# A change to a kernel

A Trainium2 kernel in Tile. Each change is traced through the code before it is run; then its result is given, and at the end why.

## The inputs

From the reference program:

~~~python
D_MODEL = 1024
BATCH = 1
SEQ = 512
DEPTH = 1
ATT_HEADS = 16
ATT_KV_HEADS = 2
ATT_HEAD_DIM = 64
WINDOW = 128
ATT_BLOCK = 128
SSD_EXPAND = 2
SSD_D_INNER = SSD_EXPAND * D_MODEL
SSD_HEAD_DIM = 64
SSD_HEADS = SSD_D_INNER // SSD_HEAD_DIM
SSD_GROUPS = 4
SSD_STATE = 128
SSD_CONV = 4
SSD_CHUNK = 128
FFN_HIDDEN = -(-8 * D_MODEL // (3 * 256)) * 256
LN_EPS = 1e-5
RMS_EPS = 1e-5
DEEPNORM_ALPHA = (2 * DEPTH) ** 0.25
DEEPNORM_BETA = (8 * DEPTH) ** -0.25
Q_DIM = ATT_HEADS * ATT_HEAD_DIM
KV_DIM = ATT_KV_HEADS * ATT_HEAD_DIM
BC_DIM = SSD_GROUPS * SSD_STATE
CONV_DIM = SSD_D_INNER + 2 * BC_DIM
IN_SIZES = (Q_DIM, KV_DIM, KV_DIM, SSD_D_INNER, SSD_D_INNER, BC_DIM, BC_DIM, SSD_HEADS, 2 * D_MODEL)
IN_DIM = sum(IN_SIZES)
kernel_name = 'hybrid_ssd_swa_sink_alibi_deepnorm'
~~~

The reference program's inputs, by name, type and shape:

~~~text
x: float32 [1, 512, 1024]
ln_in_g: float32 [1024]
ln_in_b: float32 [1024]
w_in: float32 [1, 1024, 8480]
conv_w: float32 [1, 4, 3072]
conv_b: float32 [1, 3072]
dt_bias: float32 [1, 32]
a_log: float32 [1, 32]
d_skip: float32 [1, 32]
ssd_norm_w: float32 [1, 2048]
att_sinks: float32 [1, 16]
w_ssd_out: float32 [1, 2048, 1024]
w_att_out: float32 [1, 1024, 1024]
w_mix_out: float32 [1, 1024, 1024]
ln_mix_g: float32 [1, 1024]
ln_mix_b: float32 [1, 1024]
w_ffn_gate: float32 [1, 1024, 2816]
w_ffn_up: float32 [1, 1024, 2816]
w_ffn_down: float32 [1, 2816, 1024]
ln_ffn_g: float32 [1, 1024]
ln_ffn_b: float32 [1, 1024]
~~~

## The kernel

This version passes the check below.

~~~python
from contextlib import ExitStack
import numpy as np
import concourse.bass as bass
import concourse.tile as tile
from concourse import mybir
from concourse.masks import make_identity
from concourse._compat import with_exitstack
F32 = mybir.dt.float32
F32R = mybir.dt.float32r
I32 = mybir.dt.int32
AF = mybir.ActivationFunctionType
ALU = mybir.AluOpType
AX = mybir.AxisListType
P = 128
S = 512
D = 1024
NT = S // P
KD = D // P
NQ = 8
NG = 4
NH = 32
NF = 22
EPS = 1e-5
ALPHA = 2.0 ** 0.25
BIG = 1e30
RAW = 4
F_ATT = (2.0, 2.0, 2.0, 4.0, 2.5)
F_SSD = ((6.0, 6.0, 6.0), (6.0, 6.0, 6.0), (6.0, 6.0, 6.0), (5.0, 5.0, 5.0))
F_END = (12.0, 3.0)
U_K, U_V, U_Q = 0, 1, 2
U_XBC = 10
U_Z = 34
U_GA = 50
U_GB = 58
U_YB = 66
U_YA = 74
U_MIX = 90
U_FG = 98
U_FU = 120
U_FD = 142
N_UNITS = 164
C_CW = 0
C_CB = 96
C_DS = 120
C_NW = 136
C_DTB = 152
C_LN = 153
N_COLS = 201
@with_exitstack
def kernel_body(
    ctx: ExitStack,
    tc: tile.TileContext,
    x: bass.AP,
    wall: bass.AP,
    wdt: bass.AP,
    pcol: bass.AP,
    a_log: bass.AP,
    sinks: bass.AP,
    ln_in: bass.AP,
    ln_mix: bass.AP,
    ln_ffn: bass.AP,
    out: bass.AP,
):
    nc = tc.nc
    ctx.enter_context(tc.manual_schedule(engines={mybir.EngineType.PE}))
    PSUM = bass.MemoryType.PSUM
    def pool(name, bufs=1, **kw):
        return tc.tile_pool(name=name, bufs=bufs, reuse_waits="tile", **kw)
    const = ctx.enter_context(pool("const"))
    wp = ctx.enter_context(pool("wp"))
    dram = ctx.enter_context(tc.tile_pool(name="dram", bufs=1, space=bass.MemoryType.DRAM))
    ident = const.tile([P, P], F32, name="ident")
    make_identity(nc, ident)
    tri = const.tile([P, P], F32, name="tri")
    nc.gpsimd.memset(tri, 1.0)
    nc.gpsimd.affine_select(
        out=tri, in_=tri, pattern=[[1, P]], compare_op=ALU.is_ge, fill=0.0,
        base=0, channel_multiplier=-1,
    )
    ones = const.tile([P, P], F32, name="ones")
    nc.gpsimd.memset(ones, 1.0)
    eps_t = const.tile([P, 1], F32, name="eps_t")
    nc.gpsimd.memset(eps_t, EPS)
    pc = const.tile([P, N_COLS], F32, name="pc")
    al_b = const.tile([P, NH], F32, name="al_b")
    snk = const.tile([P, 16], F32, name="snk")
    nsnk = const.tile([P, 16], F32, name="nsnk")
    class Units:
        def __init__(self, order, ahead, slots):
            self.order, self.ahead, self.slots = order, ahead, slots
            self.raws, self.split, self.nload, self.nsplit, self.pos = {}, {}, 0, 0, 0
        def load(self, upto):
            while self.nload < min(upto, len(self.order)):
                w = wp.tile([P, D], F32, name="w_raw", tag="w_raw", bufs=RAW)
                nc.sync.dma_start(out=w, in_=wall[self.order[self.nload]])
                self.raws[self.nload] = w
                self.nload += 1
        def prepare(self, upto, eng=None):
            while self.nsplit < min(upto, len(self.order)):
                self.load(self.nsplit + RAW)
                w = self.raws.pop(self.nsplit)
                pl, tag, bufs = self.slots(self.order[self.nsplit])
                hi = pl.tile([P, D], F32R, name="w_hi", tag=tag + "h", bufs=bufs)
                lo = pl.tile([P, D], F32R, name="w_lo", tag=tag + "l", bufs=bufs)
                nc.scalar.copy(out=hi, in_=w)
                (eng or nc.vector).tensor_sub(out=lo, in0=w, in1=hi.bitcast(F32))
                self.split[self.nsplit] = (hi, lo)
                self.nsplit += 1
        def next(self, unit, kt=KD, ahead=None):
            assert self.order[self.pos] == unit, (self.pos, self.order[self.pos], unit)
            self.prepare(self.pos + (self.ahead if ahead is None else ahead))
            hi, lo = self.split.pop(self.pos)
            self.pos += 1
            return tuple(a.rearrange("p (k n) -> p k n", k=kt) for a in (hi, lo))
    def mm3(ps, lhs, rhs, start, stop):
        (lh, ll), (rh, rl) = lhs, rhs
        nc.tensor.matmul(ps, lh, rh, start=start, stop=False)
        nc.tensor.matmul(ps, lh, rl, start=False, stop=False)
        nc.tensor.matmul(ps, ll, rh, start=False, stop=stop)
    class Filler:
        def __init__(self):
            self.q, self.done, self.owed = [], set(), 0.0
        def add(self, name, gen):
            self.q.append((name, gen))
        def step(self):
            while self.q:
                name, gen = self.q[0]
                try:
                    next(gen)
                    return True
                except StopIteration:
                    self.q.pop(0)
                    self.done.add(name)
            return False
        def fill(self, us):
            self.owed += us / 0.65
            while self.owed >= 1.0 and self.step():
                self.owed -= 1.0
            self.owed = min(self.owed, 1.0)
        def need(self, name):
            while name not in self.done:
                if not self.step():
                    assert name in self.done, name
                self.owed -= 1.0
    def ln_stats(pl, src):
        st = pl.tile([P, 2, 6], F32, name="ln_st", tag="ln_st", bufs=2)
        for i in range(2):
            nc.vector.bn_stats(out=st[:, i], in_=src[:, i * 512:(i + 1) * 512])
        mv = pl.tile([P, 2], F32, name="ln_mv", tag="ln_mv", bufs=3)
        nc.vector.bn_aggr(out=mv, in_=st)
        rs = pl.tile([P, 1], F32, name="ln_rs", tag="ln_rs", bufs=3)
        nc.scalar.activation(rs, mv[:, 1:2], AF.Sqrt, bias=eps_t, scale=1.0)
        return mv[:, 0:1], rs
    def normalize(src, mean, rs):
        nc.vector.tensor_scalar(
            out=src, in0=src, scalar1=mean, scalar2=rs, op0=ALU.subtract, op1=ALU.mult)
    def affine(src, dst, gb):
        nc.gpsimd.tensor_mul(dst, src, gb[:, 0])
        nc.gpsimd.tensor_add(dst, dst, gb[:, 1])
    def load_gb(gb, ap):
        nc.sync.dma_start(out=gb, in_=ap.unsqueeze(0).broadcast_to([P, 2, D]))
    def transposed_k(pp, f, srcs, k, ln, hi, lo, lo_eng):
        n = len(srcs) * P
        ps = pp.tile([P, n], F32, name="ps_tr", tag="ax")
        for i, t in enumerate(srcs):
            nc.tensor.transpose(ps[:, i * P:(i + 1) * P], t[:, k * P:(k + 1) * P], ident)
        g = pc[:, C_LN + 16 * ln + k:C_LN + 16 * ln + k + 1]
        b = pc[:, C_LN + 16 * ln + 8 + k:C_LN + 16 * ln + 8 + k + 1]
        nc.scalar.activation(hi, ps, AF.Identity, bias=b, scale=g)
        nc.vector.tensor_scalar(out=f, in0=ps, scalar1=g, scalar2=b, op0=ALU.mult, op1=ALU.add)
        lo_eng.tensor_sub(out=lo, in0=f, in1=hi.bitcast(F32))
    def split_to(hi, lo, src):
        nc.scalar.copy(out=hi, in_=src)
        nc.vector.tensor_sub(out=lo, in0=src, in1=hi.bitcast(F32))
    h_d = dram.tile([S, D], F32, name="h_d")
    a_d = dram.tile([P, P], F32, name="a_d")
    e_d = dram.tile([P, P], F32, name="e_d")
    def xbc(g):
        return [U_XBC + 16 + g, U_XBC + 20 + g] + [U_XBC + 4 * g + t for t in range(4)]
    x0 = xbc(0)
    order = [U_K, U_V, U_Q, U_Q + 1, U_Q + 2]
    for t in range(3, NQ):
        order += [x0.pop(0), U_Q + t]
    order += x0
    order += [U_GB + f for f in range(KD)]
    order += [U_YB + f for f in range(KD)]
    for g in range(NG):
        if g + 1 < NG:
            order += xbc(g + 1)
        order += [U_Z + 4 * g + t for t in range(4)]
        if g > 0:
            order += [U_YA + 4 * (g - 1) + i for i in range(4)]
    order += [U_GA, U_GA + 1, U_GA + 2, U_GA + 3, U_YA + 12, U_YA + 13,
              U_GA + 4, U_GA + 5, U_YA + 14, U_GA + 6, U_GA + 7, U_YA + 15]
    units = Units(order, 3, lambda u: (wp, "w_", 3))
    p1 = ctx.enter_context(ExitStack())
    ph1 = p1.enter_context(pool("ph1"))
    psA = p1.enter_context(tc.tile_pool(name="psA", bufs=3, space=PSUM))
    psX = p1.enter_context(tc.tile_pool(name="psX", bufs=5, space=PSUM))
    hT_hi = ph1.tile([P, KD, S], F32R, name="hT_hi")
    hT_lo = ph1.tile([P, KD, S], F32R, name="hT_lo")
    x_sb = ph1.tile([P, NT, D], F32, name="x_sb", tag="tB")
    filler = Filler()
    fill, need = filler.fill, filler.need
    def axt(shape, name):
        return psX.tile(shape, F32, name=name, tag="ax")
    def acc_tile(name):
        return psA.tile([P, S], F32, name=name, tag="mm")
    def product(unit, a_hi, a_lo, evac):
        ps = acc_tile("ps_mm")
        hi, lo = units.next(unit)
        for k in range(KD):
            mm3(ps, (hi[:, k], lo[:, k]), (a_hi[:, k], a_lo[:, k]), k == 0, k == KD - 1)
            if k == KD - 1:
                evac(ps)
            yield
    def cols(t):
        return t.rearrange("p (g j c t) -> p g j c t", g=NG, j=2, c=NT)
    dtv = const.tile([P, P], F32, name="dtv")
    dec = const.tile([P, P], F32, name="dec")
    cdec = const.tile([P, P], F32, name="cdec")
    nac = const.tile([P, P], F32, name="nac")
    def dt_chain(w, ps):
        dtr = w[0:NH, 0:S]
        xd, ee, ss, s2, pl, dA, acT, eT, ea = (w[:, (4 + i) * P:(5 + i) * P] for i in range(9))
        ea = ea[:, 0:NH]
        nc.scalar.activation(dtr, ps[0:NH], AF.Identity, bias=pc[0:NH, C_DTB:C_DTB + 1], scale=1.0)
        yield
        pst = axt([P, NT, NH], "ps_dtT")
        for c in range(NT):
            nc.tensor.transpose(pst[:, c], dtr[:, c * P:(c + 1) * P], ident[0:NH, 0:NH])
        xd5 = cols(xd)
        pst5 = pst.rearrange("p c (g t j) -> p g j c t", g=NG, t=4)
        for g in range(NG):
            nc.vector.tensor_copy(xd5[:, g], pst5[:, g])
        nc.vector.scalar_tensor_tensor(out=ee, in0=xd, scalar=-1.0, in1=xd, op0=ALU.mult, op1=ALU.min)
        nc.scalar.activation(ee, ee, AF.Exp)
        nc.vector.tensor_scalar_add(ss, ee, 2.0)
        nc.vector.reciprocal(ss, ss)
        nc.vector.tensor_mul(ss, ss, ee)
        nc.vector.tensor_mul(s2, ss, ss)
        nc.vector.tensor_scalar_mul(pl, s2, 1.0 / 17.0)
        for n in range(7, 0, -1):
            nc.vector.scalar_tensor_tensor(
                out=pl, in0=pl, scalar=1.0 / (2 * n + 1), in1=s2, op0=ALU.add, op1=ALU.mult)
        nc.vector.scalar_tensor_tensor(out=pl, in0=pl, scalar=1.0, in1=ss, op0=ALU.add, op1=ALU.mult)
        nc.vector.tensor_scalar_max(xd, xd, 0.0)
        nc.vector.scalar_tensor_tensor(out=dtv, in0=pl, scalar=2.0, in1=xd, op0=ALU.mult, op1=ALU.add)
        nc.scalar.activation(ea, al_b, AF.Exp)
        ea5 = ea.rearrange("p (g t j) -> p g j t", g=NG, t=4)
        dA5, dt5 = cols(dA), cols(dtv)
        for g in range(NG):
            for j in range(2):
                nc.vector.scalar_tensor_tensor(
                    out=dA5[:, g, j], in0=dt5[:, g, j], scalar=-1.0,
                    in1=ea5[:, g, j].unsqueeze(1).broadcast_to([P, NT, 4]), op0=ALU.mult, op1=ALU.mult)
        yield
        ps1 = axt([P, P], "ps_ac")
        nc.tensor.matmul(ps1, tri, dA, start=True, stop=True)
        ps2 = axt([P, P], "ps_tot")
        nc.tensor.matmul(ps2, ones, dA, start=True, stop=True)
        ps3 = axt([P, P], "ps_acT")
        nc.tensor.matmul(ps3, dA, tri, start=True, stop=True)
        nc.vector.tensor_scalar_mul(nac, ps1, -1.0)
        nc.scalar.activation(cdec, ps2, AF.Exp)
        nc.vector.tensor_add(dec, ps2, nac)
        nc.scalar.activation(dec, dec, AF.Exp)
        nc.vector.tensor_copy(acT, ps3)
        nc.scalar.activation(eT, ps3, AF.Exp)
        nc.gpsimd.dma_start(out=a_d, in_=acT)
        nc.gpsimd.dma_start(out=e_d, in_=eT)
        yield
    xbc_t = {}
    def g_xbc(g, i):
        if i < 2:
            unit_i = 16 + 4 * i + g
            dst = ph1.tile([P, S], F32, name="bc_f", tag="bc", bufs=4)
        else:
            unit_i = 4 * g + i - 2
            dst = ph1.tile([P, S], F32, name="xs_f", tag="xs", bufs=8)
        xbc_t[g, i] = dst
        def evac(ps):
            acc = ph1.tile([P, S], F32, name="cacc", tag="cacc", bufs=2)
            cw = C_CW + 4 * unit_i
            nc.scalar.activation(
                acc, ps, AF.Identity, bias=pc[:, C_CB + unit_i:C_CB + unit_i + 1], scale=pc[:, cw + 3:cw + 4])
            for d in range(1, 4):
                nc.vector.scalar_tensor_tensor(
                    out=acc[:, d:], in0=ps[:, :S - d], scalar=pc[:, cw + 3 - d:cw + 4 - d],
                    in1=acc[:, d:], op0=ALU.mult, op1=ALU.add)
            nc.scalar.activation(dst, acc, AF.Silu)
        yield from product(U_XBC + unit_i, hT_hi, hT_lo, evac)
    at_stack = ExitStack()
    at = at_stack.enter_context(pool("att", side="right"))
    ln_t = at.tile([P, 4, D], F32, name="ln_t", tag="attT_lo")
    wdt_sb = at.tile([P, KD, NH], F32, name="wdt_sb")
    wdt_hi = at.tile([P, KD, NH], F32R, name="wdt_hi")
    wdt_lo = at.tile([P, KD, NH], F32R, name="wdt_lo")
    kd = [at.tile([P, S], F32, name=f"kd{i}") for i in range(2)]
    vT = at.tile([P, S], F32, name="vT")
    v_sb = at.tile([P, NT, P], F32, name="v_sb")
    q_t = {}
    def evac_q(t, ps):
        q_t[t] = at.tile([P, S], F32, name="q_f", tag="q_f", bufs=3)
        nc.scalar.mul(out=q_t[t], in_=ps, mul=0.125)
    def g_q(t):
        yield from product(U_Q + t, hT_hi, hT_lo, lambda ps: evac_q(t, ps))
    def g_gb(f):
        yield from product(
            U_GB + f, hT_hi, hT_lo, lambda ps: nc.scalar.activation(tB[:, f], ps, AF.Sigmoid))
    def g_yb(f):
        yield from product(
            U_YB + f, attT_hi, attT_lo,
            lambda ps: nc.vector.tensor_tensor(out=tB[:, f], in0=tB[:, f], in1=ps, op=ALU.mult))
    def scores(t):
        kv, q = t // 4, q_t[t]
        bp = at.tile([P, 2, 2 * P], F32, name="bp", tag="bp", bufs=2)
        for j in range(2):
            nc.vector.tensor_scalar_mul(bp[:, j], relm, -(2.0 ** (-0.5 * (2 * t + j + 1))))
        sc = at.tile([P, 2, 7, P], F32, name="sc", tag="sc", bufs=2)
        for j in range(2):
            js = slice(64 * j, 64 * j + 64)
            for half in range(2):
                ps = axt([P, 2, 2 * P], "ps_sc")
                for i in range(2):
                    n = 2 * half + i
                    k0 = max(n - 1, 0) * P
                    k1 = (n + 1) * P
                    nc.tensor.matmul(
                        ps[:, i, 2 * P - (k1 - k0):], q[js, n * P:(n + 1) * P], kd[kv][js, k0:k1],
                        start=True, stop=True)
                if half == 0:
                    nc.vector.tensor_tensor(out=sc[:, j, 0], in0=ps[:, 0, P:], in1=bp[:, j, P:], op=ALU.add)
                    nc.vector.tensor_tensor(
                        out=sc[:, j, 1:3].rearrange("p b k -> p (b k)"),
                        in0=ps[:, 1], in1=bp[:, j], op=ALU.add)
                else:
                    nc.vector.tensor_tensor(
                        out=sc[:, j, 3:7].rearrange("p (n b) k -> p n (b k)", n=2),
                        in0=ps, in1=bp[:, j].unsqueeze(1).broadcast_to([P, 2, 2 * P]), op=ALU.add)
            if j == 0:
                yield
        nm = at.tile([P, 2, NT], F32, name="nm", tag="nm", bufs=2)
        nc.vector.tensor_reduce(out=nm[:, :, 0:1], in_=sc[:, :, 0:1], op=ALU.max, axis=AX.X, negate=True)
        for j in range(2):
            nc.vector.tensor_reduce(
                out=nm[:, j, 1:4], in_=sc[:, j, 1:7].rearrange("p (n b) k -> p n (b k)", n=3),
                op=ALU.max, axis=AX.X, negate=True)
        sk = slice(2 * t, 2 * t + 2)
        nc.vector.tensor_tensor(
            out=nm, in0=nm, in1=nsnk[:, sk].unsqueeze(2).broadcast_to([P, 2, NT]), op=ALU.min)
        es = at.tile([P, 2, NT], F32, name="es", tag="es", bufs=2)
        nc.vector.tensor_tensor(
            out=es, in0=nm, in1=snk[:, sk].unsqueeze(2).broadcast_to([P, 2, NT]), op=ALU.add)
        nc.scalar.activation(es, es, AF.Exp)
        sm = at.tile([P, 2, NT], F32, name="sm", tag="sm", bufs=2)
        for j in range(2):
            for n in range(NT):
                a = sc[:, j, max(2 * n - 1, 0):2 * n + 1]
                nc.scalar.activation(
                    a, a, AF.Exp, bias=nm[:, j, n:n + 1], scale=1.0, accum_out=sm[:, j, n:n + 1])
        nc.vector.tensor_add(sm, sm, es)
        nc.vector.reciprocal(sm, sm)
        for j in range(2):
            nc.vector.tensor_scalar_mul(sc[:, j, 0], sc[:, j, 0], sm[:, j, 0:1])
            a = sc[:, j, 1:7].rearrange("p (n b) k -> p n (b k)", n=3)
            nc.gpsimd.tensor_tensor(
                out=a, in0=a, in1=sm[:, j, 1:4].unsqueeze(2).broadcast_to([P, 3, 2 * P]), op=ALU.mult)
        att_p[t] = sc
        yield
    att_p = {}
    def weighted_values(t):
        kv, sc = t // 4, att_p.pop(t)
        pT = at.tile([P, 2, 7, P], F32, name="pT", tag="pT", bufs=1)
        for j in range(2):
            for b0, b1 in ((0, 4), (4, 7)):
                ps = axt([P, 4, P], "ps_pt")
                for b in range(b0, b1):
                    nc.tensor.transpose(ps[:, b - b0], sc[:, j, b], ident)
                if b0 == 0:
                    nc.scalar.copy(out=pT[:, j, b0:b1], in_=ps[:, 0:b1 - b0])
                else:
                    nc.vector.tensor_copy(pT[:, j, b0:b1], ps[:, 0:b1 - b0])
            yield
        ps = axt([P, S], "ps_o")
        for n in (0, 2, 1, 3):
            w = min(2, NT - n)
            for j in range(2):
                nc.tensor.matmul(
                    ps[64 * j:64 * j + 64, n * P:(n + w) * P], v_sb[:, n, kv * 64:kv * 64 + 64],
                    pT[:, j, 2 * n:2 * n + w].rearrange("p b k -> p (b k)"),
                    start=(n == 0), stop=(n == NT - 1))
        split_to(attT_hi[:, t], attT_lo[:, t], ps)
        yield
    x0 = [(0, i) for i in range(6)]
    filler.add("q1", g_q(1))
    filler.add("q2", g_q(2))
    for t in range(3, NQ):
        filler.add(("x",) + x0[0], g_xbc(*x0.pop(0)))
        filler.add(f"q{t}", g_q(t))
    filler.add("x0", g_xbc(*x0.pop(0)))
    for f in range(KD):
        filler.add("gb", g_gb(f))
    for ti in range(NT):
        nc.sync.dma_start(out=x_sb[:, ti], in_=x[ti * P:(ti + 1) * P])
    nc.sync.dma_start(out=wdt_sb, in_=wdt)
    nc.sync.dma_start(out=pc, in_=pcol)
    units.load(3)
    gb1 = ln_t[:, 0:2]
    load_gb(gb1, ln_in)
    w = [(wdt_hi, wdt_lo)]
    ps = [axt([P, S], "ps_dt")] + [acc_tile("ps_mm") for _ in range(3)]
    ps[0] = ps[0][0:NH]
    f_t = at.tile([P, 3, S], F32, name="f_t", tag="sc", bufs=2)
    x_t = [x_sb[:, ti] for ti in range(NT)]
    def hT_tile(k):
        transposed_k(psX, f_t[:, k % 3], x_t, k, 0, hT_hi[:, k], hT_lo[:, k], nc.vector)
    with tc.manual_schedule(engines={mybir.EngineType.DVE, mybir.EngineType.Activation}):
        st = {0: ln_stats(at, x_t[0])}
        for ti in range(NT):
            if ti + 1 < NT:
                st[ti + 1] = ln_stats(at, x_t[ti + 1])
            else:
                split_to(wdt_hi, wdt_lo, wdt_sb)
            mv, rs = st[ti]
            nc.vector.reciprocal(rs, rs)
            normalize(x_t[ti], mv, rs)
        units.prepare(1)
        hT_tile(0)
        units.prepare(2, nc.gpsimd)
        hT_tile(1)
        units.prepare(3)
        w += [units.next(u, ahead=0) for u in (U_K, U_V, U_Q)]
        for k in range(KD):
            for o in range(4):
                mm3(ps[o], [a[:, k] for a in w[o]], (hT_hi[:, k], hT_lo[:, k]), k == 0, k == KD - 1)
            if k + 2 < KD:
                hT_tile(k + 2)
    for ti in range(NT):
        ht = ln_t[:, 2 + ti % 2]
        affine(x_sb[:, ti], ht, gb1)
        nc.gpsimd.dma_start(out=h_d[ti * P:(ti + 1) * P], in_=ht)
    rel_i = at.tile([P, 2 * P], I32, name="rel_i")
    nc.gpsimd.iota(rel_i, pattern=[[-1, 2 * P]], base=P, channel_multiplier=1)
    relm = at.tile([P, 2 * P], F32, name="relm")
    nc.vector.tensor_copy(relm, rel_i)
    nc.gpsimd.affine_select(
        out=relm, in_=relm, pattern=[[-1, 2 * P]], compare_op=ALU.is_ge, fill=BIG,
        base=P, channel_multiplier=1,
    )
    nc.gpsimd.affine_select(
        out=relm, in_=relm, pattern=[[1, 2 * P]], compare_op=ALU.is_ge, fill=BIG,
        base=-1, channel_multiplier=-1,
    )
    nc.sync.dma_start(out=al_b, in_=a_log.unsqueeze(0).broadcast_to([P, NH]))
    nc.sync.dma_start(out=snk, in_=sinks.unsqueeze(0).broadcast_to([P, 16]))
    nc.vector.tensor_scalar_mul(nsnk, snk, -1.0)
    dtc = dt_chain(at.tile([P, 14 * P], F32, name="dt_w", tag="pT"), ps[0])
    next(dtc)
    nc.scalar.copy(out=kd[0][0:64], in_=ps[1][0:64])
    nc.scalar.copy(out=kd[1][64:128], in_=ps[1][64:128])
    nc.gpsimd.dma_start(out=kd[0][64:128], in_=kd[0][0:64])
    nc.gpsimd.dma_start(out=kd[1][0:64], in_=kd[1][64:128])
    evac_q(0, ps[3])
    nc.scalar.copy(out=vT, in_=ps[2])
    fill(2.6)
    next(dtc)
    psv = axt([P, NT, P], "ps_vt")
    for c in range(NT):
        nc.tensor.transpose(psv[:, c], vT[:, c * P:(c + 1) * P], ident)
    nc.vector.tensor_copy(v_sb, psv)
    fill(4.0)
    s0 = scores(0)
    next(s0)
    fill(2.0)
    next(s0)
    fill(3.0)
    tB = ph1.tile([P, KD, S], F32, name="tB", tag="tB")
    attT_hi = at.tile([P, NQ, S], F32R, name="attT_hi")
    attT_lo = at.tile([P, NQ, S], F32R, name="attT_lo", tag="attT_lo")
    for t in range(NQ):
        if t + 1 < NQ:
            need(f"q{t + 1}")
            s1 = scores(t + 1)
            next(s1)
            fill(F_ATT[0])
            next(s1)
        else:
            s1 = None
            fill(F_ATT[0])
        fill(F_ATT[1])
        if t == 0:
            next(dtc)
        wv = weighted_values(t)
        next(wv)
        fill(F_ATT[2])
        next(wv)
        fill(F_ATT[3])
        next(wv)
        fill(F_ATT[4])
    for f in range(KD):
        filler.add("yb", g_yb(f))
    need("gb")
    while "yb" not in filler.done or any(n == "yb" for n, _ in filler.q):
        filler.step()
    at_stack.close()
    ya_stack = p1.enter_context(ExitStack())
    l2 = ya_stack.enter_context(pool("l2"))
    yacc = l2.tile([P, KD, S], F32, name="yacc")
    ssd_stack = ExitStack()
    sd = ssd_stack.enter_context(pool("ssd", side="right"))
    ar = a_d.rearrange("(g j c t) l -> g c j (t l)", g=NG, j=2, c=NT)
    er = e_d.rearrange("(g j c t) l -> g c j (t l)", g=NG, j=2, c=NT)
    dt5, dec5, cd5, nac5 = cols(dtv), cols(dec), cols(cdec), cols(nac)
    z_t, y_t, yn_t, L_t, E_t, a_t, h_t = {}, {}, {}, {}, {}, {}, {}
    def ssd_pre(i):
        g, c = divmod(i, NT)
        L = sd.tile([P, 2, 4, P], F32, name="L", tag="L", bufs=3)
        L_t[i] = L
        nc.sync.dma_start(
            out=L.rearrange("p j t l -> p j (t l)"),
            in_=ar[g, c].unsqueeze(0).broadcast_to([P, 2, 4 * P]))
        if c > 0:
            E = sd.tile([P, 4, P], F32, name="E", tag="E", bufs=2)
            E_t[i] = E
            for j in range(2):
                nc.sync.dma_start(
                    out=E[64 * j:64 * j + 64].rearrange("p t l -> p (t l)"),
                    in_=er[g, c, j].unsqueeze(0).broadcast_to([64, 4 * P]))
        for j in range(2):
            nc.gpsimd.tensor_tensor(
                out=L[:, j], in0=L[:, j], in1=nac5[:, g, j, c].unsqueeze(2).broadcast_to([P, 4, P]), op=ALU.add)
        Lf = L.rearrange("p j t l -> p (j t) l")
        nc.gpsimd.affine_select(
            out=Lf, in_=Lf, pattern=[[0, 8], [1, P]], compare_op=ALU.is_ge, fill=-BIG,
            base=0, channel_multiplier=-1)
        nc.scalar.activation(L, L, AF.Exp)
    def ssd_a(i):
        g, c = divmod(i, NT)
        cs = slice(c * P, (c + 1) * P)
        b_f, c_f = xbc_t[g, 0], xbc_t[g, 1]
        xs = [xbc_t[g, 2 + t] for t in range(4)]
        if c == 0:
            y = sd.tile([P, 4, S], F32, name="y_g", tag="y_g", bufs=1)
            y_t[g] = y
            for t in range(4):
                nc.scalar.mul(out=y[:, t], in_=xs[t], mul=pc[:, C_DS + 4 * g + t:C_DS + 4 * g + t + 1])
        L = L_t[i]
        ps = axt([P, P], "ps_cb")
        nc.tensor.matmul(ps, b_f[:, cs], c_f[:, cs], start=True, stop=True)
        cb = sd.tile([P, P], F32, name="cb", tag="cb", bufs=2)
        nc.scalar.copy(out=cb, in_=ps)
        Lf = L.rearrange("p j t l -> p (j t) l")
        nc.vector.tensor_tensor(out=Lf, in0=Lf, in1=cb.unsqueeze(1).broadcast_to([P, 8, P]), op=ALU.mult)
        ps = axt([P, 4, 2, 64], "ps_x")
        for t in range(4):
            nc.tensor.transpose(ps[:, t].rearrange("p j d -> p (j d)"), xs[t][:, cs], ident)
        X = sd.tile([P, 4, 2, 64], F32, name="X", tag="X", bufs=2)
        for j in range(2):
            nc.vector.tensor_tensor(
                out=X[:, :, j], in0=ps[:, :, j],
                in1=dt5[:, g, j, c].unsqueeze(2).broadcast_to([P, 4, 64]), op=ALU.mult)
        bt = Xd = None
        if c < NT - 1:
            ps = axt([P, P], "ps_bt")
            nc.tensor.transpose(ps, b_f[:, cs], ident)
            bt = sd.tile([P, P], F32, name="bt", tag="bt", bufs=2)
            nc.scalar.copy(out=bt, in_=ps)
            Xd = sd.tile([P, 4, 2, 64], F32, name="Xd", tag="Xd", bufs=2)
            for j in range(2):
                nc.gpsimd.tensor_tensor(
                    out=Xd[:, :, j], in0=X[:, :, j],
                    in1=dec5[:, g, j, c].unsqueeze(2).broadcast_to([P, 4, 64]), op=ALU.mult)
        a_t[i] = (X, bt, Xd)
    def ssd_b(i):
        g, c = divmod(i, NT)
        cs = slice(c * P, (c + 1) * P)
        y, c_f, L = y_t[g], xbc_t[g, 1], L_t.pop(i)
        X, bt, Xd = a_t.pop(i)
        h_prev = h_t.pop(g, None)
        if c < NT - 1:
            pss = axt([P, 4, 2, 64], "ps_st")
            nc.tensor.matmul(
                pss.rearrange("p t j d -> p (t j d)"), bt, Xd.rearrange("p t j d -> p (t j d)"),
                start=True, stop=True)
            h = sd.tile([P, 4, 2, 64], F32, name="h_st", tag="h_st", bufs=2)
            h_t[g] = h
            if c == 0:
                nc.scalar.copy(out=h, in_=pss)
            else:
                for j in range(2):
                    nc.gpsimd.tensor_tensor(
                        out=h[:, :, j], in0=h_prev[:, :, j],
                        in1=cd5[:, g, j, c].unsqueeze(2).broadcast_to([P, 4, 64]), op=ALU.mult)
                nc.vector.tensor_add(h, h, pss)
        if c > 0:
            pso = axt([P, 4, P], "ps_yo")
            for t in range(4):
                nc.tensor.matmul(
                    pso[:, t], h_prev[:, t].rearrange("p j d -> p (j d)"), c_f[:, cs], start=True, stop=True)
            yo = sd.tile([P, 4, P], F32, name="yo", tag="tmp", bufs=3)
            nc.vector.tensor_mul(yo, pso, E_t.pop(i))
            nc.gpsimd.tensor_add(y[:, :, cs], y[:, :, cs], yo)
        yield
        psd = axt([P, 4, P], "ps_yd")
        for t in range(4):
            for j in range(2):
                nc.tensor.matmul(
                    psd[64 * j:64 * j + 64, t], X[:, t, j], L[:, j, t], start=True, stop=True)
        nc.vector.tensor_add(y[:, :, cs], y[:, :, cs], psd)
        yield
    def g_z(g, t):
        def evac(ps):
            z = sd.tile([P, S], F32, name="z", tag="z", bufs=4)
            nc.scalar.activation(z, ps, AF.Silu)
            z_t[g, t] = z
        yield from product(U_Z + 4 * g + t, hT_hi, hT_lo, evac)
    def gate_norm(g):
        y = y_t[g]
        sq = sd.tile([P, S], F32, name="sq", tag="sq")
        for t in range(4):
            nc.vector.tensor_mul(y[:, t], y[:, t], z_t.pop((g, t)))
            if t == 0:
                nc.scalar.square(out=sq, in_=y[:, t])
            else:
                s1 = sd.tile([P, S], F32, name="s1", tag="tmp", bufs=3)
                nc.scalar.square(out=s1, in_=y[:, t])
                nc.gpsimd.tensor_add(sq, sq, s1)
        yield
        ps = axt([P, NT], "ps_ms")
        for c in range(NT):
            nc.tensor.matmul(ps[:, c:c + 1], sq[:, c * P:(c + 1) * P], ones[:, 0:1], start=True, stop=True)
        r = sd.tile([P, NT], F32, name="r", tag="r", bufs=2)
        nc.scalar.activation(r, ps, AF.Sqrt, bias=eps_t, scale=1.0 / 512.0)
        nc.vector.reciprocal(r, r)
        yield
        psb = axt([P, S], "ps_rb")
        for c in range(NT):
            nc.tensor.matmul(
                psb[:, c * P:(c + 1) * P], r[:, c:c + 1].broadcast_to([P, P]), ident, start=True, stop=True)
        yh = l2.tile([P, 4, S], F32R, name="yh", tag="yh", bufs=1)
        yl = l2.tile([P, 4, S], F32R, name="yl", tag="yl", bufs=1)
        for t in range(4):
            i = 4 * g + t
            nc.vector.scalar_tensor_tensor(
                out=y[:, t], in0=y[:, t], scalar=pc[:, C_NW + i:C_NW + i + 1], in1=psb,
                op0=ALU.mult, op1=ALU.mult)
            split_to(yh[:, t], yl[:, t], y[:, t])
        yn_t[g] = (yh, yl)
        yield
    def g_ya(g, i, evac):
        ps = [acc_tile("ps_mm"), acc_tile("ps_mm")]
        hi, lo = units.next(U_YA + 4 * g + i, 4)
        yh, yl = yn_t[g]
        for u in range(2):
            us = slice(u * P, (u + 1) * P)
            for k in range(4):
                mm3(ps[u], (hi[:, k, us], lo[:, k, us]), (yh[:, k], yl[:, k]), k == 0, k == 3)
                if k == 3:
                    evac(2 * i + u, ps[u])
                yield
    def evac_ya(g):
        def evac(f, ps):
            if g == 0:
                nc.scalar.copy(out=yacc[:, f], in_=ps)
            else:
                nc.vector.tensor_add(yacc[:, f], yacc[:, f], ps)
        return evac
    sga = {}
    def g_ga(f):
        def evac(ps):
            sga[f] = ph1.tile([P, S], F32, name="sga", tag="xs", bufs=8)
            nc.scalar.activation(sga[f], ps, AF.Sigmoid)
            nc.gpsimd.tensor_mul(yacc[:, f], yacc[:, f], sga[f])
            nc.gpsimd.tensor_add(yacc[:, f], yacc[:, f], tB[:, f])
        yield from product(U_GA + f, hT_hi, hT_lo, evac)
    def add_stage(g):
        if g + 1 < NG:
            for i in range(6):
                filler.add(f"x{g + 1}", g_xbc(g + 1, i))
        for t in range(4):
            filler.add(f"z{g}{t}", g_z(g, t))
        if g > 0:
            for i in range(4):
                filler.add(f"ya{g - 1}{i}", g_ya(g - 1, i, evac_ya(g - 1)))
        if g == NG - 1:
            for f in range(4):
                filler.add(f"ga{f}", g_ga(f))
    def all_done(prefix):
        while any(str(n).startswith(prefix) for n, _ in filler.q):
            filler.step()
    ssd_pre(0)
    ssd_pre(1)
    ssd_a(0)
    fill(4.0)
    norm = iter(())
    for i in range(NG * NT):
        g, c = divmod(i, NT)
        if c == 0 and g > 0:
            norm = gate_norm(g - 1)
            next(norm)
        if c == 0:
            add_stage(g)
        f0, f1, f2 = F_SSD[g]
        if i + 2 < NG * NT:
            ssd_pre(i + 2)
        if i + 1 < NG * NT:
            if c == NT - 1:
                all_done(f"x{g + 1}")
            ssd_a(i + 1)
        fill(f0)
        b = ssd_b(i)
        next(b)
        fill(f1)
        next(norm, None)
        next(b)
        fill(f2)
        next(norm, None)
        if c == NT - 1:
            all_done(f"z{g}")
            if g > 0:
                all_done(f"ya{g - 1}")
    norm = gate_norm(NG - 1)
    next(norm)
    fill(F_END[0])
    next(norm)
    fill(F_END[1])
    next(norm)
    ssd_stack.close()
    r3s = ExitStack()
    r3 = r3s.enter_context(pool("r3", side="right"))
    mT_hi = r3.tile([P, KD, S], F32R, name="mT_hi")
    mT_lo = r3.tile([P, KD, S], F32R, name="mT_lo")
    def evac_mix(f, ps):
        s = sga.pop(f)
        nc.vector.tensor_mul(s, s, ps)
        nc.vector.tensor_add(s, s, yacc[:, f])
        split_to(mT_hi[:, f], mT_lo[:, f], s)
    all_done("ga")
    filler.add("e", g_ya(3, 0, evac_mix))
    filler.add("e", g_ya(3, 1, evac_mix))
    filler.add("e", g_ga(4))
    filler.add("e", g_ga(5))
    filler.add("e", g_ya(3, 2, evac_mix))
    filler.add("e", g_ga(6))
    filler.add("e", g_ga(7))
    filler.add("e", g_ya(3, 3, evac_mix))
    all_done("e")
    p1.close()
    order = [U_MIX + k for k in range(KD)] * 2
    order += [U_FG, U_FU, U_FG + 1, U_FU + 1]
    for f in range(2, NF):
        order += [U_FG + f, U_FU + f, U_FD + f - 2]
    order += [U_FD + NF - 2, U_FD, U_FD + NF - 1] + [U_FD + f for f in range(1, NF)]
    ph2 = ctx.enter_context(pool("ph2"))
    units = Units(
        order, 3, lambda u: (ph2, "wf_", 4) if U_FG <= u < U_FD else (wp, "w_", 3))
    h2 = ph2.tile([P, NT, D], F32, name="h2")
    h2T_hi = ph2.tile([P, KD, S], F32R, name="h2T_hi")
    h2T_lo = ph2.tile([P, KD, S], F32R, name="h2T_lo")
    psn = ctx.enter_context(ExitStack())
    psX = psn.enter_context(tc.tile_pool(name="psN", bufs=2, space=PSUM, side="right"))
    psm = ctx.enter_context(ExitStack())
    ps0 = psm.enter_context(tc.tile_pool(name="psM0", bufs=2, space=PSUM))
    ps1 = psm.enter_context(tc.tile_pool(name="psM1", bufs=4, space=PSUM))
    gb2 = ph2.tile([P, 2, D], F32, name="gb2", tag="ln_gb")
    load_gb(gb2, ln_mix)
    res = []
    for ti in range(NT):
        hr = r3.tile([P, D], F32, name="h_r", tag="h_r", bufs=4)
        nc.scalar.dma_start(out=hr, in_=h_d[ti * P:(ti + 1) * P])
        res.append(hr)
    def h2T_tile(half, k):
        cs = slice(256 * half, 256 * half + 256)
        transposed_k(
            psX, r3.tile([P, 256], F32, name="ln_f", tag="ln_f", bufs=3), [res[2 * half], res[2 * half + 1]], k, 1, h2T_hi[:, k, cs], h2T_lo[:, k, cs],
            nc.vector if k % 2 else nc.gpsimd)
    for half in range(2):
        toks = (2 * half, 2 * half + 1)
        acc = {}
        for ti in toks:
            pp = ps0 if ti == 1 else ps1
            acc[ti] = [pp.tile([P, S], F32, name="ps_mix", tag="mm") for _ in range(2)]
        for k in range(KD):
            hi, lo = units.next(U_MIX + k, 2)
            for ti in toks:
                ts = slice(ti * P, (ti + 1) * P)
                for o in range(2):
                    mm3(acc[ti][o], (mT_hi[:, k, ts], mT_lo[:, k, ts]), (hi[:, o], lo[:, o]),
                        k == 0, k == KD - 1)
            if half == 1 and k == 5:
                units.prepare(2 * KD + 4)
            if half == 1 and k >= 4:
                h2T_tile(0, 2 * (k - 4))
                h2T_tile(0, 2 * (k - 4) + 1)
        for ti in toks:
            hr = res[ti]
            for o in range(2):
                os = slice(o * 512, (o + 1) * 512)
                nc.vector.scalar_tensor_tensor(
                    out=hr[:, os], in0=hr[:, os], scalar=ALPHA, in1=acc[ti][o], op0=ALU.mult, op1=ALU.add)
            mean, rs = ln_stats(r3, hr)
            nc.vector.reciprocal(rs, rs)
            normalize(hr, mean, rs)
    psm.close()
    psF = ctx.enter_context(tc.tile_pool(name="psF", bufs=4, space=PSUM))
    def ff_product(ps, w, cs):
        hi, lo = w
        for k in range(KD):
            mm3(ps[:, cs], (hi[:, k], lo[:, k]), (h2T_hi[:, k, cs], h2T_lo[:, k, cs]), k == 0, k == KD - 1)
    first = []
    for i, u in enumerate((U_FG, U_FU, U_FG + 1, U_FU + 1)):
        first.append((psF.tile([P, S], F32, name="ps_ff", tag="mm"), units.next(u, ahead=4 - i)))
    for ps, w in first:
        ff_product(ps, w, slice(0, 256))
    for k in range(KD):
        h2T_tile(1, k)
    for ps, w in first:
        ff_product(ps, w, slice(256, 512))
    for ti in range(NT):
        affine(res[ti], h2[:, ti], gb2)
    psn.close()
    r3s.close()
    psD = ctx.enter_context(tc.tile_pool(name="psD", bufs=4, space=PSUM))
    r4 = ctx.enter_context(pool("r4", side="right"))
    hB_hi = r4.tile([P, NF, S // 2], F32R, name="hB_hi")
    hB_lo = r4.tile([P, NF, S // 2], F32R, name="hB_lo")
    gb3 = ph2.tile([P, 2, D], F32, name="gb3", tag="ln_gb")
    load_gb(gb3, ln_ffn)
    hA = {}
    def hidden(f, pg, pu):
        sg = r4.tile([P, S], F32, name="sgf", tag="sgf", bufs=2)
        nc.scalar.activation(sg, pg, AF.Silu)
        nc.vector.tensor_mul(sg, sg, pu)
        hA_hi = r4.tile([P, S // 2], F32R, name="hA_hi", tag="hA_hi", bufs=3)
        hA_lo = r4.tile([P, S // 2], F32R, name="hA_lo", tag="hA_lo", bufs=3)
        split_to(hA_hi, hA_lo, sg[:, 0:256])
        split_to(hB_hi[:, f], hB_lo[:, f], sg[:, 256:512])
        hA[f] = (hA_hi, hA_lo)
    def down(ps, hl, f, o, wd):
        hi, lo = wd
        mm3(ps, hl, (hi[:, o], lo[:, o]), f == 0, f == NF - 1)
    def cut(hl, i):
        return tuple(a[:, i * P:(i + 1) * P] for a in hl)
    def final(ti, acc):
        y = r4.tile([P, D], F32, name="y_o", tag="y_o", bufs=2)
        for o in range(2):
            os = slice(o * 512, (o + 1) * 512)
            nc.vector.scalar_tensor_tensor(
                out=y[:, os], in0=h2[:, ti, os], scalar=ALPHA, in1=acc[o], op0=ALU.mult, op1=ALU.add)
        mean, rs = ln_stats(r4, y)
        nc.vector.reciprocal(rs, rs)
        for o in range(2):
            os = slice(o * 512, (o + 1) * 512)
            nc.vector.scalar_tensor_tensor(
                out=y[:, os], in0=y[:, os], scalar=mean, in1=gb3[:, 0, os], op0=ALU.subtract, op1=ALU.mult)
            nc.vector.scalar_tensor_tensor(
                out=y[:, os], in0=y[:, os], scalar=rs, in1=gb3[:, 1, os], op0=ALU.mult, op1=ALU.add)
            nc.sync.dma_start(out=out[ti * P:(ti + 1) * P, os], in_=y[:, os])
    accA = [[psD.tile([P, S], F32, name="ps_da", tag="dn") for _ in range(2)] for _ in range(2)]
    def down_a(f):
        wd = units.next(U_FD + f, 2)
        hl = hA.pop(f)
        for i in range(2):
            for o in range(2):
                down(accA[i][o], cut(hl, i), f, o, wd)
    def down_b(f):
        wd = units.next(U_FD + f, 2)
        for i in range(2):
            for o in range(2):
                down(accB[i][o], cut((hB_hi[:, f], hB_lo[:, f]), i), f, o, wd)
    hidden(0, first[0][0], first[1][0])
    hidden(1, first[2][0], first[3][0])
    for f in range(2, NF):
        pss = []
        for u in (U_FG, U_FU):
            ps = psF.tile([P, S], F32, name="ps_ff", tag="mm")
            ff_product(ps, units.next(u + f), slice(0, S))
            pss.append(ps)
        hidden(f, *pss)
        down_a(f - 2)
    down_a(NF - 2)
    accB = [[psF.tile([P, S], F32, name="ps_db", tag="mm") for _ in range(2)] for _ in range(2)]
    down_b(0)
    down_a(NF - 1)
    for i in range(2):
        final(i, accA[i])
    for f in range(1, NF - 3):
        down_b(f)
    last = [(f, units.next(U_FD + f, 2)) for f in range(NF - 3, NF)]
    for i in range(2):
        for o in range(2):
            for f, wd in last:
                down(accB[i][o], cut((hB_hi[:, f], hB_lo[:, f]), i), f, o, wd)
        final(2 + i, accB[i])
_INS = ['x', 'wall', 'wdt', 'pcol', 'a_log', 'sinks', 'ln_in', 'ln_mix', 'ln_ffn']
_OUTS = [((512, 1024), 'float32')]
def _layout(inp):
    a = {k: np.asarray(v) for k, v in inp.items()}
    w_in = a['w_in'][0]
    def tiles(w, k):
        n = 1024 // k
        kk = w.shape[0] // P
        return w.reshape(kk // k, k, P, w.shape[1] // n, n).transpose(0, 3, 2, 1, 4).reshape(-1, P, 1024)
    o = 0
    part = {}
    for name, size in (('q', 1024), ('k', 128), ('v', 128), ('z', 2048), ('xs', 2048), ('b', 512),
                       ('c', 512), ('dt', 32), ('ga', 1024), ('gb', 1024)):
        part[name] = w_in[:, o:o + size]
        o += size
    wall = np.concatenate(
        [tiles(part[n], 8) for n in ('k', 'v', 'q', 'xs', 'b', 'c', 'z', 'ga', 'gb')]
        + [tiles(a['w_att_out'][0], 8), tiles(a['w_ssd_out'][0], 4), a['w_mix_out'][0].reshape(8, P, 1024),
           tiles(a['w_ffn_gate'][0], 8), tiles(a['w_ffn_up'][0], 8), a['w_ffn_down'][0].reshape(22, P, 1024)])
    wdt = part['dt'].reshape(8, P, 32).transpose(1, 0, 2)
    cw = a['conv_w'][0].reshape(4, 24, P).transpose(2, 1, 0).reshape(P, 96)
    cb = a['conv_b'][0].reshape(24, P).T
    ds = np.repeat(a['d_skip'][0].reshape(16, 2), 64, axis=1).T
    nw = a['ssd_norm_w'][0].reshape(16, P).T
    dtb = np.tile(a['dt_bias'][0], 4).reshape(P, 1)
    lns = [a['ln_in_g'], a['ln_in_b'], a['ln_mix_g'][0], a['ln_mix_b'][0], a['ln_ffn_g'][0], a['ln_ffn_b'][0]]
    pcol = np.concatenate([cw, cb, ds, nw, dtb] + [v.reshape(8, P).T for v in lns], axis=1)
    return {
        'x': a['x'][0], 'wall': wall, 'wdt': wdt, 'pcol': pcol, 'a_log': a['a_log'][0],
        'sinks': a['att_sinks'][0],
        'ln_in': np.stack([a['ln_in_g'], a['ln_in_b']]),
        'ln_mix': np.stack([a['ln_mix_g'][0], a['ln_mix_b'][0]]),
        'ln_ffn': np.stack([a['ln_ffn_g'][0], a['ln_ffn_b'][0]]),
    }
def kernel(**inputs):
    import numpy as _np
    import concourse.bacc as _bacc
    import concourse.tile as _tile
    from concourse import mybir as _mybir
    from concourse.bass_utils import run_bass_kernel_spmd as _run
    laid = _layout(inputs)
    nc = _bacc.Bacc("TRN2", target_bir_lowering=False, num_devices=1)
    arrays, args = {}, []
    for name in _INS:
        a = _np.ascontiguousarray(laid[name])
        arrays[f"in_{name}_dram"] = a
        args.append(nc.dram_tensor(f"in_{name}_dram", a.shape, _mybir.dt.from_np(a.dtype), kind="ExternalInput").ap())
    for i, (shape, dtype) in enumerate(_OUTS):
        dt = _mybir.dt.from_np(_np.dtype(dtype))
        args.append(nc.dram_tensor(f"out_{i}_dram", shape, dt, kind="ExternalOutput").ap())
    with _tile.TileContext(nc) as tc:
        kernel_body(tc, *args)
    r = _run(nc, [arrays], core_ids=[0])
    got = tuple(r.results[0][f"out_{i}_dram"] for i in range(len(_OUTS)))
    return got[0].reshape(1, 512, 1024)
~~~

## The check

Each version is built for the chip and then run in the instruction-level simulator with its race detector on. The run must end, and the outputs must be finite and agree with the reference within bounds. A version can fail by a data race, a semaphore race, a deadlock, NaN or inf, wrong values, a read of memory that it has not written, or a refusal by the build. The simulator fills memory that was never written with NaN and refuses most reads of bytes that still belong to an earlier tile. Tile gives a tile its slot at its first write; tiles of one tag take their slots in the order in which the code first writes them, while other ready work may be reordered; a deadlock over slots is found when the kernel is built.

## Change 1, to the kernel above

~~~diff
--- before.py
+++ after.py
@@ -23,10 +23,11 @@
 EPS = 1e-5
 ALPHA = 2.0 ** 0.25
 BIG = 1e30
+LAST = 7
 RAW = 4
 F_ATT = (2.0, 2.0, 2.0, 4.0, 2.5)
 F_SSD = ((6.0, 6.0, 6.0), (6.0, 6.0, 6.0), (6.0, 6.0, 6.0), (5.0, 5.0, 5.0))
-F_END = (12.0, 3.0)
+F_END = (12.0, 4.0, 8.0)
 U_K, U_V, U_Q = 0, 1, 2
 U_XBC = 10
 U_Z = 34
@@ -99,11 +100,11 @@
             while self.nsplit < min(upto, len(self.order)):
                 self.load(self.nsplit + RAW)
                 w = self.raws.pop(self.nsplit)
-                pl, tag, bufs = self.slots(self.order[self.nsplit])
+                pl, tag, bufs = self.slots(self.nsplit, self.order[self.nsplit])
                 hi = pl.tile([P, D], F32R, name="w_hi", tag=tag + "h", bufs=bufs)
                 lo = pl.tile([P, D], F32R, name="w_lo", tag=tag + "l", bufs=bufs)
                 nc.scalar.copy(out=hi, in_=w)
-                (eng or nc.vector).tensor_sub(out=lo, in0=w, in1=hi.bitcast(F32))
+                self.last = (eng or nc.vector).tensor_sub(out=lo, in0=w, in1=hi.bitcast(F32))
                 self.split[self.nsplit] = (hi, lo)
                 self.nsplit += 1
         def next(self, unit, kt=KD, ahead=None):
@@ -159,7 +160,7 @@
         nc.gpsimd.tensor_add(dst, dst, gb[:, 1])
     def load_gb(gb, ap):
         nc.sync.dma_start(out=gb, in_=ap.unsqueeze(0).broadcast_to([P, 2, D]))
-    def transposed_k(pp, f, srcs, k, ln, hi, lo, lo_eng):
+    def transposed_k(pp, f, srcs, k, ln, hi, lo, lo_eng, on_act=False):
         n = len(srcs) * P
         ps = pp.tile([P, n], F32, name="ps_tr", tag="ax")
         for i, t in enumerate(srcs):
@@ -167,8 +168,11 @@
         g = pc[:, C_LN + 16 * ln + k:C_LN + 16 * ln + k + 1]
         b = pc[:, C_LN + 16 * ln + 8 + k:C_LN + 16 * ln + 8 + k + 1]
         nc.scalar.activation(hi, ps, AF.Identity, bias=b, scale=g)
-        nc.vector.tensor_scalar(out=f, in0=ps, scalar1=g, scalar2=b, op0=ALU.mult, op1=ALU.add)
-        lo_eng.tensor_sub(out=lo, in0=f, in1=hi.bitcast(F32))
+        if on_act:
+            nc.scalar.activation(f, ps, AF.Identity, bias=b, scale=g)
+        else:
+            nc.vector.tensor_scalar(out=f, in0=ps, scalar1=g, scalar2=b, op0=ALU.mult, op1=ALU.add)
+        return lo_eng.tensor_sub(out=lo, in0=f, in1=hi.bitcast(F32))
     def split_to(hi, lo, src):
         nc.scalar.copy(out=hi, in_=src)
         nc.vector.tensor_sub(out=lo, in0=src, in1=hi.bitcast(F32))
@@ -190,9 +194,8 @@
         order += [U_Z + 4 * g + t for t in range(4)]
         if g > 0:
             order += [U_YA + 4 * (g - 1) + i for i in range(4)]
-    order += [U_GA, U_GA + 1, U_GA + 2, U_GA + 3, U_YA + 12, U_YA + 13,
-              U_GA + 4, U_GA + 5, U_YA + 14, U_GA + 6, U_GA + 7, U_YA + 15]
-    units = Units(order, 3, lambda u: (wp, "w_", 3))
+    order += [U_GA + f for f in range(KD)] + [U_YA + 12 + i for i in range(4)]
+    units = Units(order, 3, lambda i, u: (wp, "w_", 3))
     p1 = ctx.enter_context(ExitStack())
     ph1 = p1.enter_context(pool("ph1"))
     psA = p1.enter_context(tc.tile_pool(name="psA", bufs=3, space=PSUM))
@@ -224,7 +227,7 @@
         dtr = w[0:NH, 0:S]
         xd, ee, ss, s2, pl, dA, acT, eT, ea = (w[:, (4 + i) * P:(5 + i) * P] for i in range(9))
         ea = ea[:, 0:NH]
-        nc.scalar.activation(dtr, ps[0:NH], AF.Identity, bias=pc[0:NH, C_DTB:C_DTB + 1], scale=1.0)
+        first = nc.scalar.activation(dtr, ps[0:NH], AF.Identity, bias=pc[0:NH, C_DTB:C_DTB + 1], scale=1.0)
         yield
         pst = axt([P, NT, NH], "ps_dtT")
         for c in range(NT):
@@ -246,7 +249,8 @@
         nc.vector.scalar_tensor_tensor(out=pl, in0=pl, scalar=1.0, in1=ss, op0=ALU.add, op1=ALU.mult)
         nc.vector.tensor_scalar_max(xd, xd, 0.0)
         nc.vector.scalar_tensor_tensor(out=dtv, in0=pl, scalar=2.0, in1=xd, op0=ALU.mult, op1=ALU.add)
-        nc.scalar.activation(ea, al_b, AF.Exp)
+        with tc.issue_after(first.ins):
+            nc.scalar.activation(ea, al_b, AF.Exp)
         ea5 = ea.rearrange("p (g t j) -> p g j t", g=NG, t=4)
         dA5, dt5 = cols(dA), cols(dtv)
         for g in range(NG):
@@ -414,7 +418,7 @@
     f_t = at.tile([P, 3, S], F32, name="f_t", tag="sc", bufs=2)
     x_t = [x_sb[:, ti] for ti in range(NT)]
     def hT_tile(k):
-        transposed_k(psX, f_t[:, k % 3], x_t, k, 0, hT_hi[:, k], hT_lo[:, k], nc.vector)
+        return transposed_k(psX, f_t[:, k % 3], x_t, k, 0, hT_hi[:, k], hT_lo[:, k], nc.vector)
     with tc.manual_schedule(engines={mybir.EngineType.DVE, mybir.EngineType.Activation}):
         st = {0: ln_stats(at, x_t[0])}
         for ti in range(NT):
@@ -428,6 +432,7 @@
         units.prepare(1)
         hT_tile(0)
         units.prepare(2, nc.gpsimd)
+        pool_ins = units.last
         hT_tile(1)
         units.prepare(3)
         w += [units.next(u, ahead=0) for u in (U_K, U_V, U_Q)]
@@ -435,15 +440,18 @@
             for o in range(4):
                 mm3(ps[o], [a[:, k] for a in w[o]], (hT_hi[:, k], hT_lo[:, k]), k == 0, k == KD - 1)
             if k + 2 < KD:
-                hT_tile(k + 2)
-    for ti in range(NT):
-        ht = ln_t[:, 2 + ti % 2]
-        affine(x_sb[:, ti], ht, gb1)
-        nc.gpsimd.dma_start(out=h_d[ti * P:(ti + 1) * P], in_=ht)
+                dve_ins = hT_tile(k + 2)
+    with tc.issue_after(pool_ins.ins):
+        for ti in range(NT):
+            ht = ln_t[:, 2 + ti % 2]
+            affine(x_sb[:, ti], ht, gb1)
+            nc.gpsimd.dma_start(out=h_d[ti * P:(ti + 1) * P], in_=ht)
     rel_i = at.tile([P, 2 * P], I32, name="rel_i")
+    relm = at.tile([P, 2 * P], F32, name="relm")
     nc.gpsimd.iota(rel_i, pattern=[[-1, 2 * P]], base=P, channel_multiplier=1)
-    relm = at.tile([P, 2 * P], F32, name="relm")
-    nc.vector.tensor_copy(relm, rel_i)
+    with tc.issue_after(dve_ins.ins):
+        nc.vector.tensor_copy(relm, rel_i)
+        nc.vector.tensor_scalar_mul(nsnk, snk, -1.0)
     nc.gpsimd.affine_select(
         out=relm, in_=relm, pattern=[[-1, 2 * P]], compare_op=ALU.is_ge, fill=BIG,
         base=P, channel_multiplier=1,
@@ -454,7 +462,6 @@
     )
     nc.sync.dma_start(out=al_b, in_=a_log.unsqueeze(0).broadcast_to([P, NH]))
     nc.sync.dma_start(out=snk, in_=sinks.unsqueeze(0).broadcast_to([P, 16]))
-    nc.vector.tensor_scalar_mul(nsnk, snk, -1.0)
     dtc = dt_chain(at.tile([P, 14 * P], F32, name="dt_w", tag="pT"), ps[0])
     next(dtc)
     nc.scalar.copy(out=kd[0][0:64], in_=ps[1][0:64])
@@ -684,7 +691,7 @@
             for i in range(4):
                 filler.add(f"ya{g - 1}{i}", g_ya(g - 1, i, evac_ya(g - 1)))
         if g == NG - 1:
-            for f in range(4):
+            for f in range(KD):
                 filler.add(f"ga{f}", g_ga(f))
     def all_done(prefix):
         while any(str(n).startswith(prefix) for n, _ in filler.q):
@@ -726,6 +733,7 @@
     next(norm)
     fill(F_END[1])
     next(norm)
+    fill(F_END[2])
     ssd_stack.close()
     r3s = ExitStack()
     r3 = r3s.enter_context(pool("r3", side="right"))
@@ -737,14 +745,8 @@
         nc.vector.tensor_add(s, s, yacc[:, f])
         split_to(mT_hi[:, f], mT_lo[:, f], s)
     all_done("ga")
-    filler.add("e", g_ya(3, 0, evac_mix))
-    filler.add("e", g_ya(3, 1, evac_mix))
-    filler.add("e", g_ga(4))
-    filler.add("e", g_ga(5))
-    filler.add("e", g_ya(3, 2, evac_mix))
-    filler.add("e", g_ga(6))
-    filler.add("e", g_ga(7))
-    filler.add("e", g_ya(3, 3, evac_mix))
+    for i in range(4):
+        filler.add("e", g_ya(3, i, evac_mix))
     all_done("e")
     p1.close()
     order = [U_MIX + k for k in range(KD)] * 2
@@ -754,7 +756,8 @@
     order += [U_FD + NF - 2, U_FD, U_FD + NF - 1] + [U_FD + f for f in range(1, NF)]
     ph2 = ctx.enter_context(pool("ph2"))
     units = Units(
-        order, 3, lambda u: (ph2, "wf_", 4) if U_FG <= u < U_FD else (wp, "w_", 3))
+        order, 3,
+        lambda i, u: (ph2, "wf_", 4) if U_FG <= u < U_FD or 0 < len(order) - i - 3 <= 4 else (wp, "w_", 3))
     h2 = ph2.tile([P, NT, D], F32, name="h2")
     h2T_hi = ph2.tile([P, KD, S], F32R, name="h2T_hi")
     h2T_lo = ph2.tile([P, KD, S], F32R, name="h2T_lo")
@@ -772,9 +775,9 @@
         res.append(hr)
     def h2T_tile(half, k):
         cs = slice(256 * half, 256 * half + 256)
-        transposed_k(
-            psX, r3.tile([P, 256], F32, name="ln_f", tag="ln_f", bufs=3), [res[2 * half], res[2 * half + 1]], k, 1, h2T_hi[:, k, cs], h2T_lo[:, k, cs],
-            nc.vector if k % 2 else nc.gpsimd)
+        return transposed_k(
+            psX, r3.tile([P, 256], F32, name="ln_f", tag="ln_f", bufs=3), [res[2 * half], res[2 * half + 1]], k, 1,
+            h2T_hi[:, k, cs], h2T_lo[:, k, cs], nc.gpsimd, on_act=True)
     for half in range(2):
         toks = (2 * half, 2 * half + 1)
         acc = {}
@@ -814,11 +817,12 @@
     for ps, w in first:
         ff_product(ps, w, slice(0, 256))
     for k in range(KD):
-        h2T_tile(1, k)
+        pool_ins = h2T_tile(1, k)
     for ps, w in first:
         ff_product(ps, w, slice(256, 512))
-    for ti in range(NT):
-        affine(res[ti], h2[:, ti], gb2)
+    with tc.issue_after(pool_ins.ins):
+        for ti in range(NT):
+            affine(res[ti], h2[:, ti], gb2)
     psn.close()
     r3s.close()
     psD = ctx.enter_context(tc.tile_pool(name="psD", bufs=4, space=PSUM))
@@ -883,11 +887,11 @@
     accB = [[psF.tile([P, S], F32, name="ps_db", tag="mm") for _ in range(2)] for _ in range(2)]
     down_b(0)
     down_a(NF - 1)
-    for i in range(2):
-        final(i, accA[i])
-    for f in range(1, NF - 3):
+    for f in range(1, NF - LAST):
         down_b(f)
-    last = [(f, units.next(U_FD + f, 2)) for f in range(NF - 3, NF)]
+        if f in (4, 9):
+            final(f // 5, accA[f // 5])
+    last = [(f, units.next(U_FD + f, 2, ahead=LAST - f + NF - LAST)) for f in range(NF - LAST, NF)]
     for i in range(2):
         for o in range(2):
             for f, wd in last:
~~~

### Trace

1. Hunks in order.
- Constants: `LAST = 7`; `F_END` gains a third entry.
- `Units.prepare`: `slots` takes the index and the unit; `self.last` keeps the split's subtraction.
- `transposed_k`: an `on_act` branch writes `f` with ScalarE; the low-part subtraction is returned.
- First `order`: `U_GA` to `U_GA+7`, then `U_YA+12` to `U_YA+15`.
- `dt_chain`: the Exp of `al_b` sits in an `issue_after`.
- `hT_tile`, `pool_ins`, `dve_ins`: handles for ordering. The affine of h goes under `issue_after`; `relm`'s copy and the `nsnk` multiply go under another; the old `nsnk` line is removed.
- `add_stage(3)` adds eight `g_ga`; a `fill(F_END[2])` is added; the end queue keeps only `g_ya(3, i)`.
- Second `Units`: some late down units move to tag `wf_`.
- `h2T_tile` uses Pool and `on_act=True`; the second affine is under `issue_after`.
- Tail: `final` is placed inside the `down_b` loop; the last 7 units are kept live.

2. Slots callback. Both lambdas now accept `(i, u)`, matching `self.slots(self.nsplit, self.order[self.nsplit])`. The second reads `len(order)` by closure; the name was rebound to the second list before that lambda is called. Length is 16 + 4 + 20·3 + 3 + 21 = 104. The predicate `0 < 104 - i - 3 <= 4` holds for i = 97 to 100. These are f = 15 to 18, and 101 to 103 (f = 19 to 21) stay on `w_`.

3. Can seven live units fit? Four on `wf_` with 4 slots, three on `w_` with 3 slots. `ahead=LAST - f + NF - LAST` is 22 - f: at f = 15 position 97 gives upto 104, and at f = 21 position 103 gives 104. Index 97 is already prepared by `down_b(14)`, whose position 96 with ahead 2 gives 98. The `w_` slots reused by 101 to 103 belong to 94 to 96, f = 12, 13, 14, whose matmuls are written before the `last` list. The older `wf_` holders are gate and up units, all consumed. No circular slot wait.

4. Accumulation in the tail. `down_b` runs f = 0, then 1 to 14, then `last` gives 15 to 21, so `f == NF - 1` still stops each group. `final(f // 5, ...)` is called at f = 4 with 0 and f = 9 with 1, after `down_a(21)` closed `accA`. Rows 0 to 255 are still written once each.

5. Do the eight early `g_ga` block on tag `xs`? Eight slots: `sga` 0 to 3 take group 2's, `sga` 4 to 7 take group 3's, which are last read by the transposes in `ssd_a(15)`, traced at i = 14. Before that, i = 12 and 13 give about 2·15/0.65 = 46 filler steps. The queue has 32 z steps and 32 ya steps ahead of any ga, so no ga product precedes `ssd_a(15)` on PE. From i = 14 on, roughly 46 further steps plus 24/0.65 ≈ 37 at the end come close to 128 = 64 + 64; `all_done("ga")` runs any remainder.

6. Order of units and data for ga. The queue is z3, ya2, ga0 to ga7, then the end's ya3; `order` has the same sequence, so the assert in `next` holds. `g_ga`'s multiply reads `yacc[:, f]` after ya2 items are drained from a FIFO queue. ya3 goes through `evac_mix`, which pops `sga[f]` already filled. `yh` is single-slot, and ya2's reads precede `gate_norm(3)`'s write: `all_done(f"ya{g - 1}")` closes that.

7. `on_act`: ScalarE reads PSUM and writes SBUF fp32, legal; the Pool subtraction has both inputs `f` and `hi` in SBUF, so GpSimd's lack of PSUM access is respected. The function is the same affine form.

8. Ordering handles. `pool_ins` at first is the Pool subtraction of prepare(2); the second is the Pool subtraction of the last `h2T_tile(1, 7)`. `affine` and the gpsimd DMA are Pool work traced afterwards. `dve_ins` is the Vector subtraction of `hT_tile(7)`, and it precedes what hangs on it. In `dt_chain`, `first` precedes the Exp on ScalarE. These edges all point forward, with no cycle seen.

9. `relm`'s tile() call moved above the iota. A slot comes with the first write, which is still `nc.vector.tensor_copy(relm, rel_i)` after the iota wrote `rel_i`. Nothing reads `relm` earlier.

10. Who writes `snk` before the moved read? The new text is `nc.vector.tensor_scalar_mul(nsnk, snk, -1.0)` inside `with tc.issue_after(dve_ins.ins):`. After it come two `affine_select` calls, then `nc.sync.dma_start(out=al_b, ...)`, then `nc.sync.dma_start(out=snk, in_=sinks...)`. Earlier mentions of `snk`, apart from the body of `scores`, which is called later: only `snk = const.tile([P, 16], F32, name="snk")`, which writes nothing. The early loads fill `x_sb`, `wdt_sb`, `pc`, raw weights and `gb1`, none of them `snk`. The removed line was the one following the DMA.

11. Could dependency tracking repair this? It follows access history in traced order. At the multiply `snk` has no writer, so no read-after-write wait is made; the later DMA becomes a write-after-read that waits for the multiply. `issue_after(dve_ins.ins)` adds an edge only from the Vector subtraction, which does not touch `snk`. So on every schedule the multiply precedes the DMA, and it reads 16 columns on 128 partitions that nobody has filled. `snk` even lacks a slot then, since its first write is later.

12. What would follow if it ran: `nsnk` holds NaN fill, and `tensor_tensor(... nsnk ..., op=ALU.min)` in `scores(0)` takes it in. The read itself comes first. How the builder reports a read of a tile with no prior write is not printed.

13. Weighing. The slot counts, unit order, accumulation groups and engine legality close. One fault is certain on every schedule: the multiply consumes `snk` ahead of its only writer. The forecast is a failure as a read of never-written memory, ahead of any NaN further on or a different builder refusal.

Verdict before the run: it reads memory that it has not written, or goes out of bounds (chance of passing: 3 in 100).

### Result

The version read memory that it had not written, or went out of bounds.

~~~text
RuntimeError: Attempt to read data for sbuf tensor snk_79 (id: 12) accessed memory that's uninitialized
~~~

## Trying a fix

Step 10 found it: the message's `snk_79` is tile `snk`, read by the moved `nsnk` multiply before the `sinks` DMA. The repair must put that multiply after the DMA; keeping it under `issue_after(dve_ins.ins)` preserves the intended queue order. `al_b` is loaded before its Exp.

~~~diff
--- before.py
+++ after.py
@@ -452,5 +452,4 @@
     with tc.issue_after(dve_ins.ins):
         nc.vector.tensor_copy(relm, rel_i)
-        nc.vector.tensor_scalar_mul(nsnk, snk, -1.0)
     nc.gpsimd.affine_select(
         out=relm, in_=relm, pattern=[[-1, 2 * P]], compare_op=ALU.is_ge, fill=BIG,
@@ -463,4 +462,6 @@
     nc.sync.dma_start(out=al_b, in_=a_log.unsqueeze(0).broadcast_to([P, NH]))
     nc.sync.dma_start(out=snk, in_=sinks.unsqueeze(0).broadcast_to([P, 16]))
+    with tc.issue_after(dve_ins.ins):
+        nc.vector.tensor_scalar_mul(nsnk, snk, -1.0)
     dtc = dt_chain(at.tile([P, 14 * P], F32, name="dt_w", tag="pT"), ps[0])
     next(dtc)
~~~

The multiply now has the DMA as its traced writer, so it gets a wait and reads filled columns before `scores(0)` uses `nsnk`. The extra edge points forward on the Vector engine and closes no cycle. No tile or byte is added. What remains is a fault the first one hid in the simulated run; one over the seven live down units on four `wf_` and three `w_` slots, or over `sga` on the eight `xs` slots, would have shown when the kernel was built. Both counts close, so a pass is likely. Chance of passing: 90 in 100.

The patched version passed the check.

The run confirms that with the multiply after the `sinks` load no other fault stops the build or the simulated run, so the slot counts the forecast worried about held there (the patched version was not run on a chip). The patch cures the fault: `nsnk` is now computed from loaded columns. The `issue_after(dve_ins.ins)` edge stays; of the change only the multiply's earlier place in the code is given up, and no second place needs mending.

## Why change 1 failed

The deciding rule is the check's own: most instructions, this multiply among them, may not read bytes that nothing has written. Tile tracks dependencies from the accesses traced so far, so a load written later in the code can only become a write after the read. In the passing kernel the multiply stood directly after the load and waited for it.

A chip would be exposed too (not run): `nsnk` becomes the negative of leftover bytes. It enters `scores` only as a shift through `op=ALU.min`, while `es` reads the loaded `snk`. The shift cancels for moderate values, but a huge leftover can spoil or underflow the softmax, so correctness depends on stale bytes.

The trace in hindsight. The forecast before the first run was right. Steps 10 and 11 decided it, and both hold on the order of the read and the load. The recounts hold: 104 units, indices 97 to 100 for f = 15 to 18, 64 plus 64 filler steps, 24/0.65 about 37. One statement in step 3 is false: the 2 in `units.next(U_FD + f, 2)` is `kt`, so `ahead` keeps its default of 3, position 96 gives 99: `down_b(13)` prepares index 97 and `down_b(14)` prepares index 98; the slot conclusion is not affected, and the patched version's pass agrees with it.

The result settles step 12's doubt about reporting: the build accepted the read, and the simulator stopped at it. Step 11's remark that `snk` "lacks a slot then" follows from the rule that Tile gives a tile its slot at its first write; the message shows that the read was still resolved to an SBUF tensor. The NaN path of step 12 was never reached.

To carry over. When a statement is moved up into a block that orders it behind another instruction, check that the writer of each tile it reads still comes earlier in the code; an added order edge to an unrelated instruction supplies no data.
